# A change to a kernel

A Trainium2 kernel in raw Bass. Each change is traced through the code before it is run; then its result is given, and at the end why.

## The inputs

From the reference program:

~~~python
D_MODEL = 2048
BATCH = 1
SEQ = 256
DEPTH = 1
ATTN_HEADS = 8
HEAD_DIM = 128
ATTN_WIDTH = ATTN_HEADS * HEAD_DIM
CONV_WIDTH = D_MODEL // 2
CONV_K = 3
MOBA_BLOCK = 256
MOBA_TOP_K = 3
QUERY_CHUNK = 64
D_FF = 4 * D_MODEL
PLE_DIM = 256
RMS_EPS = 1e-6
IN_SIZES = (ATTN_WIDTH, ATTN_WIDTH, ATTN_WIDTH, CONV_WIDTH, CONV_WIDTH, CONV_WIDTH, D_MODEL, D_MODEL)
IN_COLS = sum(IN_SIZES)
N_MIXERS = 2
N_META = 16
CONV_WIDTH_2 = 31
HEAD_DIM_2 = 64
N_HEADS = D_MODEL // HEAD_DIM_2
N_KV_HEADS = N_HEADS // 8
GROUP = N_HEADS // N_KV_HEADS
WINDOW = 128
BLOCK = 128
N_BUCKETS = 32
MAX_DISTANCE = 128
D_FF_2 = ((8 * D_MODEL + 3 * 256 - 1) // (3 * 256)) * 256
QKV_WIDTH = (N_HEADS + 2 * N_KV_HEADS) * HEAD_DIM_2
LN_EPS = 1e-5
NEG_INF = -1e30
_drawn_inputs = setup_inputs
def setup_inputs(seed=0):
    out = dict(first_inputs(seed))
    for name, value in second_inputs(seed + 1).items():
        if name != "x":
            out[name + "_2"] = value
    return out
def setup_inputs(seed=0):
    import zlib
    import numpy as np
    out = dict(_drawn_inputs(seed))
    spreads = {}
    factors = {'g_q': 8.0,
     'g_k': 8.0,
     'g_ple': 8.0,
     'conv_b_in_2': 4.461,
     'conv_b_dw_2': 2.784,
     'conv_ln_g_2': 4.317,
     'conv_ln_b_2': 4.998,
     'conv_b_out_2': 3.063,
     'norm_mix_pre_2': 4.579,
     'norm_mix_post_2': 5.173,
     'norm_ffn_pre_2': 4.368,
     'norm_ffn_post_2': 6.367}
    for name, (base, spread) in spreads.items():
        noise = np.random.default_rng([zlib.crc32(name.encode()), seed]).standard_normal(out[name].shape)
        drawn = base * np.exp(spread * noise) if base else spread * noise
        out[name] = jnp.asarray(drawn.astype(out[name].dtype))
    for name, factor in factors.items():
        out[name] = (out[name] * factor).astype(out[name].dtype)
    return out
~~~

## The kernel

This version passes the check below. Parts that the changes do not touch are left out, as marked.

~~~python
# ... lines 1 to 3 stand in the diff
F32 = mybir.dt.float32
F32R = mybir.dt.float32r
ALU = mybir.AluOpType
ACT = mybir.ActivationFunctionType
AX_X = mybir.AxisListType.X
ds = bass.ds
P = 128
D = 2048
T = 256
KT = D // P
# ... lines 14 to 18 left out
META = 16
TM = T + META
TAPS2 = 31
FF2 = 5632
RMS_EPS, LN_EPS = 1e-6, 1e-5
SCALE = HD ** -0.5
NEG = -1e30
RING = 4
UNIT = 1024
HPW = 256
# ... lines 29 to 35 stand in the diff
CENTRE_TILES = 4
FIRST_CENTRED = 14
WIDE = 512
LAST_UNITS = 6
XSLOTS = 4
# ... lines 41 to 48 left out
    at, hp, unit = {}, 0, 0
    for name, n, per in sizes:
        at[name] = (hp, unit)
# ... lines 52 to 54 left out
def two_block_kernel(nc, io, out):
    at, _, UNITS = plan()
    with ExitStack() as ctx:
        def sb(name, shape, dt=F32, where=ctx):
            return where.enter_context(nc.sbuf_tensor(name, shape, dt))
        def sem(name):
            return ctx.enter_context(nc.semaphore(name))
        r = sb("r", [P, KT, T])
        A = sb("A", [P, KT, 2 * TM], F32R)
# ... lines 64 to 67 left out
        work = sb("work", [P, 12804])
        cross = sb("cross", [P, 2, T])
        s = sb("s", [P, 2, 2, TM])
        sq = sb("sq", [P, 2 * T])
        acc = sb("acc", [P, 2 * T])
        var = sb("var", [P, 2 * T])
        root = sb("root", [P, 2 * T])
        rstd = sb("rstd", [P, TM])
        ident = sb("ident", [P, P])
        ones_r = sb("ones_r", [P, P], F32R)
        three = sb("three", [P, 1])
        gv = sb("gv", [P, 2, P])
        taps2 = sb("taps2", [P, KT, TAPS2])
# ... lines 81 to 90 left out
        gp = ctx.enter_context(nc.psum_tensor("gp", [P, 4, 512], F32))
        xp = ctx.enter_context(nc.psum_tensor("xp", [P, 4, 512], F32))
        ones = ones_r[:].bitcast(F32)
# ... lines 94 to 119 left out
        cin2 = area(0, KT, LEN2)
        V = area(KT * LEN2, KT, T)
        U = area(KT * LEN2 + KT * T, KT, T)
        F = area(0, KT, T)
        FT = work[:, 0:2 * D].rearrange("p (a d) -> p a d", a=2)
        GT = r[:].rearrange("p k t -> p (k t)").rearrange("p (a d) -> p a d", a=2)
        wide_gain = work[:, KT * T + 2 * D + T * 2:KT * T + 3 * D + T * 2]
        square_sums = taps2[:, 0, 0:10].rearrange("p (a n) -> p a n", a=2)
# ... lines 128 to 130 left out
        centre, minus_centre = var[:, T:2 * T], xp[:, 1, 0:T]
        tile_squares = [root, cross[:].rearrange("p m t -> p (m t)")]
# ... lines 133 to 139 stand in the diff
            i = n - (UNITS - 2) if isinstance(n, int) else -1
# ... lines 141 to 147 left out
        tok = small
        def by_token(bank):
            return xp[:, bank, T:T + 8].rearrange("p (a t) -> p a t", t=2)
# ... lines 151 to 153 left out
        vec["b_in"], vec["b_dw"], vec["ln_g"], vec["ln_b"] = (0, 48), (0, 80), (0, 96), (0, 112)
# ... lines 155 to 160 stand in the diff
            return sum(DVE_END - first_tap(k) for k in range(i))
        def col(name, i):
            half, c = vec[name]
            return gv[:, half, ds(c + i, 1)]
        loaded = [sem(f"loaded{i}") for i in range(RING)]
        hi_ready, lo_ready, unit_used = sem("hi_ready"), sem("lo_ready"), sem("unit_used")
        cross_out, evacuated = sem("cross_out"), sem("evacuated")
# ... lines 168 to 174 left out
        stat_ready, var_ready, root_ready = sem("stat_ready"), sem("var_ready"), sem("root_ready")
        inverse_ready = sem("inverse_ready")
        newton, rstd_ready = sem("newton"), sem("rstd_ready")
        r_updated, r_hi, r_ready = sem("r_updated"), sem("r_hi"), sem("r_ready")
# ... lines 179 to 195 left out
        c2_normed, c2_sig, c2_pad = sem("c2_normed"), sem("c2_sig"), sem("c2_pad")
        tap_done, v_ready, last_halves = sem("tap_done"), sem("v_ready"), sem("last_halves")
        diag_ready, diag_last_ready, pe_tapped = sem("diag_ready"), sem("diag_last_ready"), sem("pe_tapped")
        seeded = sem("seeded")
        first_added, centre_sum, centre_ready, bias_ready = (sem("first_added"), sem("centre_sum"), sem("centre_ready"),
                                                             sem("bias_ready"))
# ... lines 202 to 223 stand in the diff
                                       "w_ple_proj", "conv_w_in_2", "conv_w_out_2", "ffn_w_gate_2", "ffn_w_up_2",
# ... lines 225 to 227 left out
        def _(sp):
            def load(n, slot, src, first=False):
                if not first:
                    sp.wait_ge(lo_ready, n - RING + 1)
                dst = stage[:, slot, :].rearrange("p (k n) -> p k n", k=src.shape[1])
                sp.dma_start(dst, src).then_inc(loaded[slot], 16)
# ... lines 234 to 277 left out
            with sp.Fori(0, 4) as rnd:
# ... lines 279 to 282 left out
                with sp.Fori(0, 4) as it:
                    for j in range(2):
                        for u in range(4):
# ... lines 286 to 297 stand in the diff
                if rnd == 0:
# ... lines 299 to 305 stand in the diff
                    for j in range(2):
# ... lines 307 to 309 left out
            def store(t, c, signal, n):
                sp.wait_ge(signal, n)
                sp.dma_start(out.rearrange("b (a p) d -> p (b a) d", p=P)[:, t, WIDE * c:WIDE * c + WIDE],
                             GT[:, t, WIDE * c:WIDE * c + WIDE]).then_inc(stored, 16)
            for c in range(4):
# ... lines 315 to 322 stand in the diff
            def step(hp, j, n0, M, kt0=0, units=4, slot0=0, ready=None, after=None, single=False, hi_first=False, mid=None):
                for u in range(units):
# ... lines 325 to 356 left out
            def body(phase, it, M, ready, hooks=None, kt0=0, single=False, hi_first=False, mid=None):
                hp0, n0 = at[phase]
                for j in range(2):
                    after = {u - 4 * j: f for u, f in (hooks or {}).items() if u // 4 == j}
                    step(hp0 + 2 * it + j, j, n0 + 8 * it + 4 * j, M, kt0, ready=ready, after=after,
                         single=single and j == 0, hi_first=hi_first, mid=mid if j == 0 else None)
# ... lines 363 to 395 left out
            def column_sums(k):
                pe.wait_ge(acc_ready, 9 * (k + 1))
                nc.tensor.matmul(xp[:, 0, 0:T], ones, acc[:, 0:T], start=True, stop=False)
                nc.tensor.matmul(xp[:, 0, 0:T], ones, acc[:, T:2 * T], start=False, stop=True).then_inc(stat_ready, 1)
# ... lines 400 to 407 left out
            def spread(n, o):
                for t in range(2):
                    pe.wait_ge(diag_made, 2 * n + t + 1)
                    done = nc.tensor.matmul(o[:, t * P:t * P + P], ones, token_diag[:, t * P:t * P + P], start=True, stop=True)
                done.then_inc(rstd_spread, 1)
            def keep_busy(n, bank):
                for _ in range(n):
                    nc.tensor.matmul(bank[:, 0:P], ones, ones, start=True, stop=True)
# ... lines 416 to 549 left out
            def conv2(i, j, after=None):
                hp0, n0 = at["conv2"]
                for u in range(4):
# ... lines 553 to 563 stand in the diff
                        nc.tensor.matmul(o, hi, A[:, kt, TM:2 * TM], start=False, stop=False)
                        done = nc.tensor.matmul(o, lo, A[:, kt, 0:TM], start=False, stop=last)
                    done.then_inc(unit_used, 1)
# ... lines 567 to 592 left out
            with pe.Fori(4, 7) as half:
                conv2(2 * half, 0, {1: [taps(2 * half - 1, 1)]})
# ... lines 595 to 601 stand in the diff
            for a in range(PE_LAST):
                t = DVE_LAST + a
                done = nc.tensor.matmul(xp[:, 3, 0:T], diag_last[:, a, :], cin2[:, KT - 1, t:t + T],
                                        start=(a == 0), stop=(a == PE_LAST - 1))
# ... lines 606 to 622 stand in the diff
            pe.wait_ge(acc_ready, 45)
            token_sums(0, lambda t: 3 * t, [acc[:, 0:T], acc[:, T:2 * T]])
            keep_busy(2, gp[:, 0, :])
            pe.wait_ge(half_squared, 1)
# ... lines 627 to 637 stand in the diff
                hi, lo = unit_homes(n, slot)
# ... lines 639 to 655 left out
            def turn_r(t):
                for k in range(KT):
                    done = nc.tensor.transpose(xp[:, k // 4, k % 4 * P:k % 4 * P + P], r[:, k, t * P:t * P + P], ident[:])
                done.then_inc(r_turned, 1)
# ... lines 660 to 666 stand in the diff
            with pe.Fori(0, 2) as it:
# ... lines 668 to 689 left out
        def _(act):
# ... lines 691 to 699 left out
            def take_cross(hp, j, units_done, waited=None, bias=None):
                act.wait_ge(*(waited or (unit_used, units_done)))
                act.wait_ge(evacuated, XSLOTS + hp)
                if bias is None:
                    nc.scalar.activation(cross[:], gp[:, 2 * j:2 * j + 2, T:2 * T], ACT.Copy).then_inc(cross_out, 1)
                else:
                    for m in range(2):
                        last = nc.scalar.activation(cross[:, m, :], gp[:, 2 * j + m, T:2 * T], ACT.Identity, bias=bias(m))
                    last.then_inc(cross_out, 1)
# ... lines 709 to 720 left out
                pass
# ... lines 722 to 735 stand in the diff
                else:
                    act.wait_ge(acc_ready, 9 * k + h + 2)
                for m in range(2):
                    t = src[:, ds(2 * h + m, 1), :]
                    last = nc.scalar.activation(t, t, ACT.Copy, scale=col(gain, 2 * h + m))
# ... lines 741 to 930 left out
            def gates(i):
                act.wait_ge(c2_normed, i + 1)
                nc.scalar.activation(s[:, i % 2, 0, :], gp[:, 2 * (i % 2) + 1, 0:TM], ACT.Sigmoid,
                                     bias=col("b_in", KT + i)).then_inc(c2_sig, 1)
# ... lines 935 to 944 left out
            def bias_minus_centre(i):
                if i > FIRST_CENTRED:
                    act.wait_ge(tap_done, taps_before(i - 1) + 1)
                nc.scalar.activation(minus_centre, centre, ACT.Identity, scale=-1.0, bias=col("b_dw", i)).then_inc(bias_ready, 1)
            def seed(i):
                act.wait_ge(evacuated, XSLOTS + at["conv2"][0] + i + 1)
                if i >= 2:
# ... lines 952 to 957 stand in the diff
                    act.wait_ge(ln_sq_added, h - 1)
                nc.scalar.activation(tile_squares[h % 2].rearrange("p (m t) -> p m t", m=2), V[:, 2 * h:2 * h + 2, :],
                                     ACT.Square).then_inc(ln_sq, 1)
# ... lines 961 to 967 left out
            for i in range(16):
# ... lines 969 to 983 left out
# ... lines 984 to 1005 stand in the diff
                    take_hi(n0 + i, n0 // RING + i // RING, i % RING)
            def silu(kt, o):
                nc.scalar.activation(o, V[:, kt, :], ACT.Silu, scale=col("ln_g", kt), bias=col("ln_b", kt)).then_inc(ln_silu, 1)
# ... lines 1009 to 1043 left out
            take_hi(n + RING, q + 1, 0)
# ... lines 1045 to 1051 stand in the diff
                nc.scalar.activation(cross[:, m, :], gp[:, 2 + m, T:2 * T], ACT.Identity,
                                     bias=col("b_out", 14 + m)).then_inc([half_crossed, cross_out][m], 1)
            for m in range(2):
                act.wait_ge(*[(half_added, 1), (evacuated, XSLOTS + hp0 + 8)][m])
# ... lines 1056 to 1063 stand in the diff
                nc.scalar.activation(part(A, 0, m, 1), r[:, m:m + 1, :], ACT.Copy, scale=col("ffn_pre", m)).then_inc(r_hi, 1)
# ... lines 1065 to 1077 left out
            def glu_sigmoid(c, gate):
                act.wait_ge(glu_normed, c + 1)
                nc.scalar.activation(root[:].rearrange("p (m t) -> p m t", m=2), gate, ACT.Sigmoid).then_inc(glu_sig, 1)
            def glu_high(c, it, gate):
                act.wait_ge(glu_mul, 2 * c + 2)
                nc.scalar.activation(B[:, ds(2 * it, 2), 0:T], gate, ACT.Copy).then_inc(glu_hi, 1)
            def glu(rnd, it, hp_done=0, units=None):
                def tail(it, j):
                    if j == 1:
                        glu_sigmoid(hp_done + it, s[:, 0, :, 0:T])
                        glu_high(hp_done + it, it, s[:, 0, :, 0:T])
                body(f"glu{rnd}", it, tail, units)
            hp0, n0 = at["glu0"]
            for u in range(3):
# ... lines 1092 to 1106 stand in the diff
                n0 = at[f"back{rnd}"][1]
# ... lines 1108 to 1130 left out
            def square(t, a, w, n, ready):
# ... lines 1132 to 1138 stand in the diff
                    square(t, WIDE * c, WIDE, 2 * c + t, (evacuated, XSLOTS + hp0 + c + 1))
            for i in range(4 * LAST_UNITS - RING):
# ... lines 1141 to 1160 stand in the diff
                dve.wait_ge(hi_ready, n + 1)
                hi, lo = unit_homes(n, slot)
                nc.vector.tensor_tensor(lo, stage[:, slot, :], hi.bitcast(F32), ALU.subtract).then_inc(lo_ready, 1)
# ... lines 1164 to 1183 left out
            def variance(k, n, eps):
# ... lines 1185 to 1190 left out
                nc.vector.tensor_tensor(t, y, y, ALU.mult).then_inc(newton, 1)
                dve.wait_ge(newton, 2 * k + 1)
                nc.vector.scalar_tensor_tensor(t, t, -1.0, v, ALU.mult, ALU.mult).then_inc(newton, 1)
# ... lines 1194 to 1211 stand in the diff
                    dve.wait_ge(r_hi, 2 * c0 + 2 * hp + m + 1)
                    nc.vector.scalar_tensor_tensor(part(M, 1, 2 * hp + m, 1, meta), r[:, ds(2 * hp + m, 1), :],
# ... lines 1214 to 1443 left out
            n2 = at["conv2"][1]
            def scaled_pair(i):
# ... lines 1446 to 1462 stand in the diff
                    o, x, w = bank[:, T - T * (t % 2):2 * T - T * (t % 2)], cin2[:, i, t:t + T], taps2[:, i, t:t + 1]
                    if t - 2 >= t0:
# ... lines 1465 to 1472 stand in the diff
            def both_sums(i, bank, n, signal):
# ... lines 1474 to 1510 stand in the diff
                dve.wait_ge(ln_hi, kt + n)
                nc.vector.tensor_tensor(part(A, 1, kt, n), o, part(A, 0, kt, n).bitcast(F32), ALU.subtract).then_inc(ln_ready, n)
# ... lines 1513 to 1538 left out
            for m in range(2):
                dve.wait_ge(*[(half_crossed, 1), (cross_out, hp0 + 8 - no_cross[0])][m])
# ... lines 1541 to 1551 stand in the diff
                nc.vector.tensor_tensor(u, u, post_rstd.unsqueeze(1).broadcast_to([P, 2, T]), ALU.mult).then_inc(post_normed, 1)
# ... lines 1553 to 1578 left out
            def glu_scale(c, four):
                nc.vector.tensor_tensor(four, four, by_rstd(4), ALU.mult).then_inc(glu_normed, 1)
                dve.wait_ge(glu_normed, c + 1)
                a, b = four[:, 0:2, :], four[:, 2:4, :]
                nc.vector.tensor_tensor(b, b, a, ALU.mult).then_inc(glu_mul, 1)
            def glu_product(c, four):
                dve.wait_ge(glu_mul, 2 * c + 1)
                dve.wait_ge(glu_sig, c + 1)
                a, b = four[:, 0:2, :], four[:, 2:4, :]
                nc.vector.tensor_tensor(a, b, root[:].rearrange("p (m t) -> p m t", m=2), ALU.mult).then_inc(glu_mul, 1)
            def glu_low(c, it, four):
                dve.wait_ge(glu_hi, c + 1)
                nc.vector.tensor_tensor(B[:, ds(2 * it, 2), T:2 * T], four[:, 0:2, :], B[:, ds(2 * it, 2), 0:T].bitcast(F32),
                                        ALU.subtract).then_inc(glu_ready, 1)
# ... lines 1593 to 1614 left out
            def back(rnd):
# ... lines 1616 to 1620 left out
                        add_panel(rnd, 2 * it + j, j, 8)
# ... lines 1622 to 1634 stand in the diff
            with dve.Fori(0, 8) as it:
# ... lines 1636 to 1659 left out
            def add_part(n, t, a, w, products):
# ... lines 1661 to 1679 stand in the diff
            def out_block(t, c, gained_by, signal):
                o = slice(WIDE * c, WIDE * c + WIDE)
                dve.wait_ge(part_gained, gained_by)
                nc.vector.scalar_tensor_tensor(GT[:, t, o], GT[:, t, o], tok[:, 3, t:t + 1], rt[:, t, o],
# ... lines 1684 to 1690 stand in the diff
            out_block(0, 3, 4, first_out)
# ... lines 1692 to 1700 stand in the diff
            nc.gpsimd.memset(ident[:], 0.0).then_inc(consts0, 1)
# ... lines 1702 to 1796 left out
            def take_lo(n, slot):
                pool.wait_ge(hi_ready, n + 1)
                nc.gpsimd.tensor_tensor(wlo[:, slot, :], stage[:, slot, :], whi[:, slot, :].bitcast(F32),
                                        ALU.subtract).then_inc(lo_ready, 1)
# ... lines 1801 to 1825 left out
            beside = {6: {0: [add_first]}, 7: {0: [lambda: take_centre(0)], 1: [lambda: take_centre(1)]},
                      8: {1: [lambda: take_centre(2)], 3: [lambda: add_sq(0)]}, 9: {3: [lambda: add_sq(1)]},
                      10: {0: [lambda: take_centre(3)], 3: [lambda: add_sq(2)]}, 11: {0: [lambda: add_v(3)], 3: [lambda: add_sq(3)]},
# ... lines 1829 to 1837 stand in the diff
# ... lines 1838 to 1842 left out
            nc.gpsimd.tensor_tensor(sq[:, 0:T], sq[:, 0:T], sq[:, T:2 * T], ALU.add).then_inc(ln_folded, 1)
            pool.wait_ge(v_ready, 15)
            pool.wait_ge(ln_folded, 2)
# ... lines 1846 to 1855 stand in the diff
            for h in range(7):
                pool.wait_ge(evacuated, XSLOTS + at["out2"][0] + h + 1)
# ... lines 1858 to 1863 stand in the diff
                nc.gpsimd.tensor_tensor(o, o, U[:, 2 * h:2 * h + 2, :], ALU.add).then_inc(r_updated, 1)
# ... lines 1865 to 1872 left out
            def take_gain(t, a, w, ready):
                pool.wait_ge(*ready)
                n = t.stop - t.start
                nc.gpsimd.tensor_tensor(GT[:, t, a:a + w], FT[:, t, a:a + w],
                                        wide_gain[:, a:a + w].unsqueeze(1).broadcast_to([P, n, w]), ALU.mult).then_inc(part_gained, 1)
# ... lines 1878 to 1888 stand in the diff
# ... lines 1889 to 1904 left out
~~~

## The check

Each version is built for the chip and then run in the instruction-level simulator with its race detector on. The run must end, and the outputs must be finite and agree with the reference within bounds. A version can fail by a data race, a semaphore race, a deadlock, NaN or inf, wrong values, a read of memory that it has not written, or a refusal by the build. The simulator fills memory that was never written with NaN and refuses most reads of bytes that still belong to an earlier tile. The race detector takes semaphore waits and drains, with what follows from them, as order. Queue order serves between TensorE's matmuls and transposes, except in the row-tile case below; on another engine it does not order a compute instruction's write after an earlier compute instruction's read, whatever the distance. It also counts as data races, when nothing orders them, two engines on one PSUM bank and 32-partition quadrant, reads included; two matmuls from different row tiles of one tiling mode into one bank and quadrant; and two Pool instructions in which different Q7 cores both read or both write the same 16 partitions, the cores being counted from each operand's start partition. A wait on an engine's compute instruction covers its earlier compute instructions. Most reads of SBUF or PSUM bytes last written under another tensor's name are refused, padding included.

## Change 1, to the kernel above

~~~diff
--- before.py
+++ after.py
@@ -1,3 +1,4 @@
+import math
 from contextlib import ExitStack
 import concourse.bass as bass
 from concourse import mybir
@@ -29,7 +30,7 @@
 PAD2 = TAPS2 - 1 - META
 LEN2 = PAD2 + META + T
 PE_TAPS = 2
-PE_LAST = 21
+PE_LAST = 22
 DVE_END = TAPS2 - PE_TAPS
 DVE_LAST = TAPS2 - PE_LAST
 REST = 15
@@ -133,7 +134,7 @@
         v_mean = sq[:, T:2 * T]
         ln_rstd = xp[:, 3, 0:T]
         rt = work[:, KT * T:KT * T + 2 * D].rearrange("p (a d) -> p a d", a=2)
-        table_ahead = work[:, 12800:12803]
+        table_ahead, minus_half = work[:, 12800:12803], work[:, 12803:12804]
         post_rstd = xp[:, 1, 0:T]
         token_diag = var[:, 0:T]
         def unit_homes(n, slot):
@@ -155,6 +156,8 @@
         for row, name in enumerate(["b_out", "mix_pre", "mix_post", "ffn_pre", "ffn_post"]):
             vec[name] = (1, 16 * row)
         vec["g_q"], vec["g_k"], vec["w_conv"] = (1, 80), (1, 81), (1, 82)
+        def unit_of_tile(u, last):
+            return (8 * (u % 2), 1 - u // 2) if last else (8 * (u // 2), u % 2)
         def first_tap(i):
             return 1 if i < FIRST_CENTRED else 0
         def taps_before(i):
@@ -202,22 +205,24 @@
         centred, ln_sq, ln_sq_added, ln_v_added, ln_folded = (sem("centred"), sem("ln_sq"), sem("ln_sq_added"),
                                                               sem("ln_v_added"), sem("ln_folded"))
         last_sum, mean_taken = sem("last_sum"), sem("mean_taken")
+        half_set = sem("half_set")
+        ln_var, rsqrt_made, stat_refined, stat_rstd = sem("ln_var"), sem("rsqrt_made"), sem("stat_refined"), sem("stat_rstd")
         mean_ready, ln_normed, ln_silu, ln_hi, ln_ready = (sem("mean_ready"), sem("ln_normed"), sem("ln_silu"),
                                                            sem("ln_hi"), sem("ln_ready"))
         last_sq, gained = sem("last_sq"), sem("gained")
         r_turned, rt_copied, gain_spread = sem("r_turned"), sem("rt_copied"), sem("gain_spread")
         panel_part, part_added, part_squared, part_gained = (sem("panel_part"), sem("part_added"), sem("part_squared"),
                                                              sem("part_gained"))
-        token_var, token_inverse, token_root, token_newton = sem("token_var"), sem("token_inverse"), sem("token_root"), sem("token_newton")
+        token_var, token_root, token_newton = sem("token_var"), sem("token_root"), sem("token_newton")
         sums_folded, mean_sq_taken, diag_made, rstd_spread = (sem("sums_folded"), sem("mean_sq_taken"), sem("diag_made"),
                                                              sem("rstd_spread"))
-        token_rstd, scaled = sem("token_rstd"), sem("scaled")
+        token_rstd = sem("token_rstd")
         post_normed, post_sq, post_gained = sem("post_normed"), sem("post_sq"), sem("post_gained")
         first_scaled, first_sum = sem("first_scaled"), sem("first_sum")
         half_crossed, half_added, half_squared = sem("half_crossed"), sem("half_added"), sem("half_squared")
         glu_normed, glu_sig, glu_mul, glu_hi, glu_ready = (sem("glu_normed"), sem("glu_sig"), sem("glu_mul"),
                                                            sem("glu_hi"), sem("glu_ready"))
-        first_out, second_out, pool_out, stored = sem("first_out"), sem("second_out"), sem("pool_out"), sem("stored")
+        first_out, second_out, stored = sem("first_out"), sem("second_out"), sem("stored")
         def tiles(w):
             return w.rearrange("o (k p) n -> p (o k) n", p=P)
         W = {n: tiles(io[n]) for n in ("w_in", "w_attn_out", "w_conv_out", "w_o", "w_up", "w_down", "w_ple_gate",
@@ -286,12 +291,16 @@
                             load(at["down0"][1] + 64 * rnd + 8 * it + 4 * j + u, u,
                                  W["w_down"][:, ds(rnd * KT + 4 * u, 4), ds(it * (2 * HPW) + j * HPW, HPW)])
             panels("gate", W["w_ple_gate"], 4, 0)
-            with sp.Fori(0, 8) as it:
+            def tile_units(it, j, last=False):
+                for u in range(4):
+                    k0, half = unit_of_tile(u, last)
+                    load(at["conv2"][1] + 8 * it + 4 * j + u, u,
+                         W["conv_w_in_2"][:, k0:k0 + 8, ds((2 * it + j) * P + half * D, P)])
+            with sp.Fori(0, 7) as it:
                 for j in range(2):
-                    for u in range(4):
-                        k0 = 8 * (u // 2)
-                        load(at["conv2"][1] + 8 * it + 4 * j + u, u,
-                             W["conv_w_in_2"][:, k0:k0 + 8, ds((2 * it + j) * P + (u % 2) * D, P)])
+                    tile_units(it, j)
+            tile_units(7, 0)
+            tile_units(7, 1, last=True)
             side_by_side("out2", W["conv_w_out_2"], 0, W["conv_w_out_2"], HPW)
             panels("out2", W["conv_w_out_2"], 4, 0, first_it=1)
             for rnd, n in enumerate((8, 8, 6)):
@@ -299,7 +308,7 @@
                     side_by_side("glu0", W["ffn_w_gate_2"], 0, W["ffn_w_up_2"], 0)
                 pairs(f"glu{rnd}", W["ffn_w_gate_2"], rnd * D, W["ffn_w_up_2"], rnd * D, n, first_it=rnd == 0)
                 if rnd == 0:
-                    sp.wait_ge(var_ready, 7)
+                    sp.wait_ge(var_ready, 5)
                     sp.dma_start(wide_gain, io["norm_ffn_post_2"].broadcast_to([P, D])).then_inc(gain_spread, 16)
                 n0 = at[f"back{rnd}"][1]
                 with sp.Fori(0, 2) as it:
@@ -315,8 +324,8 @@
                 store(0, c, first_out, c + 1)
             store(1, 0, second_out, 1)
             store(1, 1, second_out, 2)
-            store(1, 2, pool_out, 1)
-            store(1, 3, second_out, 3)
+            store(1, 2, second_out, 3)
+            store(1, 3, second_out, 4)
             sp.wait_ge(stored, 16 * 8)
         @block.tensor
         def _(pe):
@@ -553,11 +562,12 @@
                     pe.wait_ge(lo_ready, n0 + 4 * i + u + 1)
                     if u == 0:
                         pe.wait_ge(evacuated, XSLOTS + hp0 + i - 1)
-                    o = gp[:, 2 * j + u % 2, 0:TM]
+                    k0, half = unit_of_tile(u, isinstance(i, int) and i == 15)
+                    o = gp[:, 2 * j + half, 0:TM]
                     for k in range(8):
-                        kt = 8 * (u // 2) + k
+                        kt = k0 + k
                         first, last = kt == 0, kt == KT - 1
-                        if u % 2 == 0:
+                        if half == 0:
                             pe.wait_ge(r_ready, 32 + kt + 1)
                         hi, lo = whi[:, u, k * P:k * P + P], wlo[:, u, k * P:k * P + P]
                         nc.tensor.matmul(o, hi, A[:, kt, 0:TM], start=first, stop=False)
@@ -595,7 +605,7 @@
                 conv2(2 * half + 1, 1, {1: [taps(2 * half, 0)]})
             conv2(14, 0, {1: [taps(13, 1)]})
             conv2(15, 1, {1: [taps(14, 0, seed=False)]})
-            keep_busy(9, gp[:, 1, :])
+            keep_busy(7, gp[:, 1, :])
             pe.wait_ge(evacuated, XSLOTS + at["conv2"][0] + 16)
             pe.wait_ge(diag_last_ready, PE_LAST)
             pe.wait_ge(v_ready, 14)
@@ -606,17 +616,17 @@
             done.then_inc(pe_tapped, 1)
             pe.wait_ge(centre_ready, 1)
             pe.wait_ge(ln_folded, 4)
-            nc.tensor.matmul(xp[:, 0, 0:T], ones, acc[:, 0:T], start=True, stop=False)
             token_sums(2, lambda t: 2 * t, [acc])
             token_sums(2, lambda t: 4 + 2 * t, [sq])
             pe.wait_ge(v_ready, 16)
             token_sums(2, lambda t: 2 * t + 1, [V[:, KT - 1, :]])
             pe.wait_ge(ln_sq, 9)
             token_sums(2, lambda t: 4 + 2 * t + 1, [cross[:, 1, :]]).then_inc(stat_ready, 1)
+            nc.tensor.matmul(xp[:, 0, 0:T], ones, acc[:, 0:T], start=True, stop=False)
             nc.tensor.matmul(xp[:, 0, 0:T], ones, V[:, KT - 1, :], start=False, stop=True).then_inc(last_sum, 1)
+            keep_busy(2, gp[:, 3, :])
+            spread(0, ln_rstd)
             keep_busy(4, gp[:, 3, :])
-            spread(0, ln_rstd)
-            keep_busy(5, gp[:, 3, :])
             side_by_side("out2", A, (ln_ready, 0))
             with pe.Fori(1, 4) as it:
                 body("out2", it, A, (ln_ready, 0, 4))
@@ -627,11 +637,11 @@
             token_sums(0, lambda t: 3 * t + 1, [root[:, 0:T]])
             pe.wait_ge(last_sq, 1)
             token_sums(0, lambda t: 3 * t + 2, [root[:, T:2 * T]]).then_inc(stat_ready, 1)
+            keep_busy(3, gp[:, 0, :])
+            spread(1, post_rstd)
             keep_busy(4, gp[:, 0, :])
-            spread(1, post_rstd)
-            keep_busy(6, gp[:, 0, :])
             side_by_side("glu0", A, (r_ready, 48))
-            body("glu0", 1, A, (r_ready, 48, 4), {1: [lambda: column_sums(5)]})
+            body("glu0", 1, A, (r_ready, 48, 4), {4: [lambda: column_sums(5)]})
             with pe.Fori(2, 8) as it:
                 body("glu0", it, A, (r_ready, 48, 4))
             def products(o, n, slot, kt, k, t, a, w, last):
@@ -660,7 +670,7 @@
             with pe.Fori(0, 2) as it:
                 for j in range(2):
                     down_panel(0, 2 * it + j, j, 8)
-            pe.wait_ge(var_ready, 7)
+            pe.wait_ge(var_ready, 5)
             turn_r(0)
             with pe.Fori(0, 8) as it:
                 body("glu1", it, A, (r_ready, 48, 4))
@@ -722,14 +732,6 @@
             def root_of(k):
                 act.wait_ge(inverse_ready, k + 1)
                 nc.scalar.activation(root[:, 0:T], root[:, 0:T], ACT.Sqrt).then_inc(root_ready, 1)
-            def root_of_tokens(k, bank):
-                act.wait_ge(inverse_ready, k + 1)
-                nc.scalar.activation(tok[:, 2, :], by_token(bank)[:, 2, :], ACT.Sqrt).then_inc(root_ready, 1)
-            def diagonal_of_tokens(k):
-                act.wait_ge(rstd_ready, k + 1)
-                for t in range(2):
-                    nc.scalar.activation(token_diag[:, t * P:t * P + P], ident[:], ACT.Copy,
-                                         scale=tok[:, 3, t:t + 1]).then_inc(diag_made, 1)
             def apply_gain(src, gain, k, h, done):
                 if isinstance(h, int) and h == 7:
                     act.wait_ge(last_sq, done)
@@ -952,6 +954,9 @@
                     act.wait_ge(v_ready, i - 1)
                 nc.scalar.activation(xp[:, 2 + i % 2, T:2 * T], cin2[:, i, 0:T], ACT.Identity, scale=taps2[:, i, 0:1],
                                      bias=col("b_dw", i)).then_inc(seeded, 1)
+            def second_seed():
+                act.wait_ge(evacuated, XSLOTS + at["conv2"][0] + 16)
+                nc.scalar.activation(gp[:, 0, 0:T], cin2[:, KT - 1, 1:1 + T], ACT.Copy, scale=taps2[:, KT - 1, 1:2]).then_inc(seeded, 1)
             def squares_of_v(h):
                 act.wait_ge(centred, h + 1)
                 if h >= 2:
@@ -984,22 +989,21 @@
                 diagonals(i)
                 for h in squares_at.get(i, ()):
                     squares_of_v(h)
+                if i == 15:
+                    gates(15)
                 hi(2)
                 if i >= 1:
                     last_diagonals(min(2 * i - 2, PE_LAST), min(2 * i, PE_LAST))
                 if i == 15:
-                    gates(15)
                     bias_minus_centre(15)
+                    second_seed()
                 hi(3)
             squares_of_v(6)
             last_squares_of_v(14)
-            nc.scalar.activation(table_ahead[:, 1:2], ones_r[:, 0:1].bitcast(F32), ACT.Sqrt)
+            nc.scalar.activation(table_ahead[:, 2:3], ones_r[:, 0:1].bitcast(F32), ACT.Silu)
             last_squares_of_v(15)
             act.wait_ge(last_sum, 1)
             nc.scalar.activation(v_mean, xp[:, 0, 0:T], ACT.Copy, scale=1.0 / D).then_inc(mean_ready, 1)
-            root_of_tokens(4, 3)
-            diagonal_of_tokens(4)
-            nc.scalar.activation(table_ahead[:, 2:3], ones_r[:, 0:1].bitcast(F32), ACT.Silu)
             def hi_of(phase, *which):
                 n0 = at[phase][1]
                 for i in which:
@@ -1045,7 +1049,6 @@
             take_hi(n + RING + 1, q + 1, 1)
             apply_gain(U, "mix_post", 4, 6, 1)
             take_hi(n + RING + 2, q + 1, 2)
-            nc.scalar.activation(table_ahead[:, 1:2], ones_r[:, 0:1].bitcast(F32), ACT.Sqrt)
             act.wait_ge(unit_used, n + 4)
             act.wait_ge(evacuated, XSLOTS + hp0 + 7)
             for m in range(2):
@@ -1056,8 +1059,6 @@
                 nc.scalar.activation(root[:, m * T:m * T + T], U[:, KT - 2 + m, :],
                                      ACT.Square).then_inc([half_squared, last_sq][m], 1)
             take_hi(n + RING + 3, q + 1, 3)
-            root_of_tokens(5, 1)
-            diagonal_of_tokens(5)
             apply_gain(U, "mix_post", 4, 7, 1)
             for m in range(2):
                 act.wait_ge(first_sum, m + 1)
@@ -1092,15 +1093,15 @@
                 hi_of("glu0", 6 + u)
                 post_squares(2 * u)
                 post_squares(2 * u + 1)
+            take_cross(hp0, 0, n0 + 7)
             hi_of("glu0", 9)
-            take_cross(hp0, 0, n0 + 7)
             post_squares(6)
             hi_of("glu0", 10)
             post_squares(7)
             take_cross(hp0 + 1, 1, n0 + 8)
             hi_of("glu0", 11)
-            glu(0, 1, units={2: [lambda: root_of(6)], 5: [lambda: glu_sigmoid(0, F[:, 0:2, :])],
-                             6: [lambda: glu_high(0, 0, F[:, 0:2, :])]})
+            glu(0, 1, units={5: [lambda: root_of(4)], 6: [lambda: glu_sigmoid(0, F[:, 0:2, :])],
+                             7: [lambda: glu_high(0, 0, F[:, 0:2, :])]})
             with act.Fori(2, 8) as it:
                 glu(0, it)
             def converting(rnd):
@@ -1132,7 +1133,7 @@
                 act.wait_ge(*ready)
                 if n >= 2:
                     act.wait_ge(part_squared, n - 1)
-                nc.scalar.activation([acc, sq][n % 2][:, 0:w], FT[:, t, a:a + w], ACT.Square,
+                nc.scalar.activation([acc, sq][n % 2][:, 0:w], FT[:, t, a:a + w], ACT.Square, scale=2.0 / math.sqrt(D),
                                      accum_out=square_sums[:, t, n // 2 if n < 8 else 4:(n // 2 if n < 8 else 4) + 1]).then_inc(part_squared, 1)
             def panel_squares(c):
                 for t in range(2):
@@ -1141,20 +1142,10 @@
                 take_hi(n0 + RING + i, n0 // RING + 1 + i // RING, i % RING)
                 if i in (9, 15):
                     panel_squares(i // LAST_UNITS - 1)
-            nc.scalar.activation(table_ahead[:, 0:1], ones_r[:, 0:1].bitcast(F32), ACT.Sqrt)
             panel_squares(2)
-            def token_sqrt(t):
-                act.wait_ge(token_inverse, t + 1)
-                nc.scalar.activation(tok[:, 1, t:t + 1], tok[:, 1, t:t + 1], ACT.Sqrt).then_inc(token_root, 1)
             square(0, 3 * WIDE, WIDE, 6, (part_added, 1))
-            token_sqrt(0)
             square(1, 3 * WIDE, T, 7, (part_added, 2))
             square(1, 3 * WIDE + T, T, 8, (part_added, 3))
-            token_sqrt(1)
-            act.wait_ge(token_rstd, 2)
-            act.wait_ge(part_gained, 3)
-            o = GT[:, 1, 2 * WIDE:3 * WIDE]
-            nc.scalar.activation(o, o, ACT.Copy, scale=tok[:, 3, 1:2]).then_inc(scaled, 1)
         @block.vector
         def _(dve):
             def take_lo(n, slot):
@@ -1194,18 +1185,18 @@
                 dve.wait_ge(newton, 2 * k + 2)
                 nc.vector.scalar_tensor_tensor(t, t, 3.0, y, ALU.add, ALU.mult).then_inc(rstd_ready, 1)
                 dve.wait_ge(rstd_ready, k + 1)
-            def token_newton_step(k, n, bank):
-                w, v, inverse = (by_token(bank)[:, i, :] for i in range(3))
+            def rstd_of_tokens(n, value, eps, w, factor):
                 y = tok[:, 2, :]
-                dve.wait_ge(var_ready, k + 1)
-                nc.vector.reciprocal(inverse, v).then_inc(inverse_ready, 1)
-                dve.wait_ge(root_ready, k + 1)
-                nc.vector.scalar_tensor_tensor(w, v, -1.0, y, ALU.mult, ALU.mult).then_inc(newton, 1)
-                dve.wait_ge(newton, 2 * k + 1)
-                nc.vector.tensor_tensor(w, w, y, ALU.mult).then_inc(newton, 1)
-                dve.wait_ge(newton, 2 * k + 2)
-                nc.vector.scalar_tensor_tensor(tok[:, 3, :], w, 3.0, y, ALU.add, ALU.mult).then_inc(rstd_ready, 1)
-                dve.wait_ge(rstd_ready, k + 1)
+                dve.wait_ge(rsqrt_made, n + 1)
+                nc.vector.scalar_tensor_tensor(w, y, -1.0, y, ALU.mult, ALU.mult).then_inc(stat_refined, 1)
+                dve.wait_ge(stat_refined, 2 * n + 1)
+                nc.vector.scalar_tensor_tensor(w, value, eps, w, ALU.add, ALU.mult).then_inc(stat_refined, 1)
+                dve.wait_ge(stat_refined, 2 * n + 2)
+                nc.vector.scalar_tensor_tensor(tok[:, 3, :], w, 3.0, y, ALU.add, ALU.mult).then_inc(stat_rstd, 1)
+                dve.wait_ge(stat_rstd, n + 1)
+                for t in range(2):
+                    nc.vector.tensor_scalar(token_diag[:, t * P:t * P + P], ident[:], tok[:, 3, t:t + 1], factor,
+                                            ALU.mult, ALU.mult).then_inc(diag_made, 1)
                 dve.wait_ge(rstd_spread, n + 1)
             def lo_of_r(c0, M, gain, hp, meta=0):
                 for m in range(2):
@@ -1446,17 +1437,22 @@
                 dve.wait_ge(unit_used, n2 + 4 * i + 4)
                 g = gp[:, 2 * (i % 2):2 * (i % 2) + 2, 0:TM]
                 nc.vector.tensor_tensor(g, g, rstd[:].unsqueeze(1).broadcast_to([P, 2, TM]), ALU.mult).then_inc(c2_normed, 1)
+            def scaled_half(half, units, n):
+                dve.wait_ge(unit_used, n2 + 4 * 15 + units)
+                g = gp[:, 2 + half, 0:TM]
+                nc.vector.tensor_tensor(g, g, rstd[:], ALU.mult).then_inc(c2_normed, 1)
             def gated(i):
                 dve.wait_ge(c2_sig, i + 1)
+                if i == 15:
+                    dve.wait_ge(c2_normed, 17)
                 nc.vector.scalar_tensor_tensor(cin2[:, i, PAD2:LEN2], gp[:, 2 * (i % 2), 0:TM], col("b_in", i),
                                                s[:, i % 2, 0, :], ALU.add, ALU.mult).then_inc(evacuated, 1)
-            def taps(i, a, b, bank, n=DVE_END, pe_first=True):
+            def taps(i, a, b, bank, n=DVE_END):
                 t0, done = first_tap(i), taps_before(i)
                 last_odd = n - 1 - n % 2
                 if a == t0:
                     dve.wait_ge(evacuated, XSLOTS + at["conv2"][0] + i + 1)
-                    if pe_first:
-                        dve.wait_ge(pe_tapped, i + 1)
+                    dve.wait_ge(pe_tapped, i + 1)
                     if i >= FIRST_CENTRED:
                         dve.wait_ge(bias_ready, i - FIRST_CENTRED + 1)
                 for t in range(a, b):
@@ -1465,8 +1461,6 @@
                         dve.wait_ge(tap_done, done + t - 2 - t0 + 1)
                     if t == 0:
                         nc.vector.scalar_tensor_tensor(o, x, w, minus_centre, ALU.mult, ALU.add).then_inc(tap_done, 1)
-                    elif t == 1 and not pe_first:
-                        nc.vector.tensor_scalar(o, x, w, None, ALU.mult).then_inc(tap_done, 1)
                     else:
                         nc.vector.scalar_tensor_tensor(V[:, i, :] if t == last_odd else o, x, w, o,
                                                        ALU.mult, ALU.add).then_inc(tap_done, 1)
@@ -1474,37 +1468,56 @@
                 dve.wait_ge(tap_done, taps_before(i) + n - first_tap(i))
                 nc.vector.tensor_tensor(V[:, i, :], bank[:, T:2 * T], V[:, i, :], ALU.add).then_inc(signal, 1)
             for i in range(16):
-                scaled_pair(i)
-                if i >= 1:
+                if i < 15:
+                    scaled_pair(i)
+                    if i >= 1:
+                        taps(i - 1, REST, REST + 2, xp[:, 2 + (i - 1) % 2, :])
+                    gated(i)
+                else:
+                    scaled_half(0, 4, 17)
+                    gated(i)
                     taps(i - 1, REST, REST + 2, xp[:, 2 + (i - 1) % 2, :])
-                gated(i)
                 if i >= 1:
                     taps(i - 1, REST + 2, DVE_END, xp[:, 2 + (i - 1) % 2, :])
                     both_sums(i - 1, xp[:, 2 + (i - 1) % 2, :], DVE_END, v_ready)
-                if i < 15:
+                if i < 14:
                     taps(i, first_tap(i), REST, xp[:, 2 + i % 2, :])
+                elif i == 14:
+                    taps(14, 0, REST // 2, xp[:, 2, :])
+                    scaled_half(1, 2, 16)
+                    taps(14, REST // 2, REST, xp[:, 2, :])
             no_cross[0] = 16
-            last = gp[:, 0, :]
-            taps(15, 0, DVE_LAST, last, DVE_LAST, pe_first=False)
-            both_sums(15, last, DVE_LAST, last_halves)
+            last, done = gp[:, 0, :], taps_before(15)
+            dve.wait_ge(bias_ready, 2)
+            dve.wait_ge(seeded, 15)
+            last_odd = DVE_LAST - 1 - DVE_LAST % 2
+            for t in (0, *range(2, DVE_LAST)):
+                o, x, w = last[:, T - T * (t % 2):2 * T - T * (t % 2)], cin2[:, KT - 1, t:t + T], taps2[:, KT - 1, t:t + 1]
+                if t >= 2 and t != 3:
+                    dve.wait_ge(tap_done, done + max(t - 2, 1))
+                nc.vector.scalar_tensor_tensor(V[:, KT - 1, :] if t == last_odd else o, x, w, o if t else minus_centre,
+                                               ALU.mult, ALU.add).then_inc(tap_done, 1)
+            dve.wait_ge(tap_done, done + DVE_LAST - 1)
+            nc.vector.tensor_tensor(V[:, KT - 1, :], last[:, T:2 * T], V[:, KT - 1, :], ALU.add).then_inc(last_halves, 1)
             dve.wait_ge(last_halves, 1)
             dve.wait_ge(pe_tapped, 16)
             nc.vector.tensor_tensor(V[:, KT - 1, :], xp[:, 3, 0:T], V[:, KT - 1, :], ALU.add).then_inc(v_ready, 1)
             dve.wait_ge(stat_ready, 5)
-            mean_sq, v = tok[:, 0, :], by_token(3)[:, 1, :]
+            mean_sq, v = tok[:, 0, :], tok[:, 1, :]
             nc.vector.tensor_reduce(tok[:, 0:2, :], xp[:, 2, 0:8].rearrange("p (b t a) -> p b t a", b=2, t=2), AX_X,
                                     ALU.add).then_inc(sums_folded, 1)
             dve.wait_ge(sums_folded, 1)
             nc.vector.scalar_tensor_tensor(mean_sq, mean_sq, 4.0 / D ** 2, mean_sq, ALU.mult, ALU.mult).then_inc(mean_sq_taken, 1)
             dve.wait_ge(mean_sq_taken, 1)
-            nc.vector.scalar_tensor_tensor(v, tok[:, 1, :], 4.0 / D, mean_sq, ALU.mult, ALU.subtract).then_inc(var_ready, 1)
-            token_newton_step(4, 0, 3)
+            nc.vector.scalar_tensor_tensor(v, tok[:, 1, :], 4.0 / D, mean_sq, ALU.mult, ALU.subtract).then_inc(ln_var, 1)
+            dve.wait_ge(ln_var, 1)
+            rstd_of_tokens(0, v, 0.0, mean_sq, 1.0)
             def lo_of(phase, *which):
                 for i in which:
                     take_lo(at[phase][1] + i, i % RING)
             def ln_scale(kt, n):
                 v = V[:, kt:kt + n, :]
-                dve.wait_ge(mean_taken, kt // 2 + 1)
+                dve.wait_ge(mean_taken, kt + 1 if kt < 2 else kt // 2 + 2)
                 nc.vector.tensor_tensor(v, v, ln_rstd.unsqueeze(1).broadcast_to([P, n, T]), ALU.mult).then_inc(ln_normed, 1)
             def ln_low(kt, o):
                 n = o.shape[1]
@@ -1541,11 +1554,10 @@
                 nc.vector.tensor_tensor(U[:, KT - 2 + m, :], gp[:, 2 + m, 0:T], cross[:, m, :],
                                         ALU.add).then_inc([half_added, evacuated][m], 1)
             dve.wait_ge(stat_ready, 6)
-            total, v = tok[:, 0, :], by_token(1)[:, 1, :]
+            total = tok[:, 0, :]
             nc.vector.tensor_reduce(total, xp[:, 0, 0:6].rearrange("p (t a) -> p t a", a=3), AX_X, ALU.add).then_inc(sums_folded, 1)
             dve.wait_ge(sums_folded, 2)
-            nc.vector.tensor_scalar(v, total, 4.0 / D, 4.0 * RMS_EPS, ALU.mult, ALU.add).then_inc(var_ready, 1)
-            token_newton_step(5, 1, 1)
+            rstd_of_tokens(1, total, D * RMS_EPS, tok[:, 1, :], 0.5 * math.sqrt(D))
             def post_scale(h):
                 u = U[:, 2 * h:2 * h + 2, :]
                 dve.wait_ge(gained, h + 1)
@@ -1622,13 +1634,13 @@
                 no_cross[0] += 4
             first = F[:, 0:4, :]
             hp0 = at["glu0"][0]
-            lo_of("glu0", 6, 7, 8, 9)
+            lo_of("glu0", 6, 7, 8)
             add_up(hp0, 0, first[:, 0:2, :])
-            lo_of("glu0", 10)
+            lo_of("glu0", 9, 10)
             add_up(hp0 + 1, 1, first[:, 2:4, :])
             lo_of("glu0", 11)
-            glu(0, 1, units={2: [lambda: variance(6, 6, RMS_EPS)], 4: [lambda: glu_scale(0, first)],
-                             5: [lambda: glu_product(0, first)], 6: [lambda: glu_low(0, 0, first)]})
+            glu(0, 1, units={5: [lambda: variance(4, 6, RMS_EPS)], 6: [lambda: glu_scale(0, first)],
+                             7: [lambda: glu_product(0, first), lambda: glu_low(0, 0, first)]})
             with dve.Fori(2, 8) as it:
                 glu(0, it)
             back(0)
@@ -1661,19 +1673,15 @@
                 dve.wait_ge(panel_part, n)
                 o = FT[:, t, a:a + w]
                 nc.vector.tensor_tensor(o, o, products, ALU.add).then_inc(part_added, 1)
-            v, y, w = ([tok[:, i, t:t + 1] for t in range(2)] for i in range(3))
+            total, y, w = ([tok[:, i, t:t + 1] for t in range(2)] for i in range(3))
             def token_scale(t, n):
                 dve.wait_ge(part_squared, n)
-                nc.vector.tensor_reduce(w[t], square_sums[:, t, 0:4 + t], AX_X, ALU.add).then_inc(token_var, 1)
-                dve.wait_ge(token_var, 2 * t + 1)
-                nc.vector.tensor_scalar(v[t], w[t], 4.0 / D, 4.0 * RMS_EPS, ALU.mult, ALU.add).then_inc(token_var, 1)
-                dve.wait_ge(token_var, 2 * t + 2)
-                nc.vector.reciprocal(y[t], v[t]).then_inc(token_inverse, 1)
-            def token_refine(t):
+                nc.vector.tensor_reduce(total[t], square_sums[:, t, 0:4 + t], AX_X, ALU.add).then_inc(token_var, 1)
+                dve.wait_ge(token_var, t + 1)
                 dve.wait_ge(token_root, t + 1)
-                nc.vector.tensor_tensor(w[t], y[t], y[t], ALU.mult).then_inc(token_newton, 1)
+                nc.vector.scalar_tensor_tensor(w[t], y[t], -1.0, y[t], ALU.mult, ALU.mult).then_inc(token_newton, 1)
                 dve.wait_ge(token_newton, 2 * t + 1)
-                nc.vector.scalar_tensor_tensor(w[t], w[t], -1.0, v[t], ALU.mult, ALU.mult).then_inc(token_newton, 1)
+                nc.vector.scalar_tensor_tensor(w[t], total[t], 4.0 * RMS_EPS, w[t], ALU.add, ALU.mult).then_inc(token_newton, 1)
                 dve.wait_ge(token_newton, 2 * t + 2)
                 nc.vector.scalar_tensor_tensor(tok[:, 3, t:t + 1], w[t], 3.0, y[t], ALU.add, ALU.mult).then_inc(token_rstd, 1)
                 dve.wait_ge(token_rstd, t + 1)
@@ -1684,7 +1692,6 @@
                                                ALU.mult, ALU.add).then_inc(signal, 1)
             add_part(1, 0, 3 * WIDE, WIDE, gp[:, 2, :])
             token_scale(0, 7)
-            token_refine(0)
             dve.wait_ge(rt_copied, 2)
             for c in range(3):
                 out_block(0, c, c + 1, first_out)
@@ -1692,9 +1699,9 @@
             add_part(2, 1, 3 * WIDE, T, gp[:, 3, 0:T])
             add_part(3, 1, 3 * WIDE + T, T, gp[:, 0, 0:T])
             token_scale(1, 9)
-            token_refine(1)
             out_block(1, 0, 1, second_out)
             out_block(1, 1, 2, second_out)
+            out_block(1, 2, 3, second_out)
             out_block(1, 3, 6, second_out)
         @block.gpsimd
         def _(pool):
@@ -1829,9 +1836,11 @@
                       12: {0: [lambda: take_centre(4)], 3: [lambda: add_v(4)]}, 13: {3: [lambda: add_sq(4)]},
                       14: {0: [lambda: take_centre(5)], 3: [lambda: add_v(5)]}, 15: {1: [lambda: add_sq(5)]}}
             nc.gpsimd.memset(sq[:], LN_EPS * D / (2 * P))
+            nc.gpsimd.memset(minus_half, -0.5).then_inc(half_set, 1)
             for i in range(16):
                 for u in range(RING):
-                    take_lo(n0 + RING + 4 * i + u, u)
+                    if i < 15 or u < 3:
+                        take_lo(n0 + RING + 4 * i + u, u)
                     for f in beside.get(i, {}).get(u, ()):
                         f()
             take_centre(6)
@@ -1846,10 +1855,16 @@
             nc.gpsimd.tensor_tensor(acc[:, 0:T], acc[:, 0:T], V[:, KT - 2, :], ALU.add).then_inc(ln_folded, 1)
             pool.wait_ge(ln_sq, 8)
             nc.gpsimd.tensor_tensor(sq[:, 0:T], sq[:, 0:T], cross[:, 0, :], ALU.add).then_inc(ln_folded, 1)
+            take_lo(n0 + RING + 63, 3)
+            def rsqrt_of(value, eps, o, signal, *ready):
+                pool.wait_ge(*ready)
+                nc.gpsimd.tensor_tensor(o, value, minus_half.broadcast_to([P, o.shape[-1]]), ALU.pow).then_inc(signal, 1)
+            pool.wait_ge(half_set, 1)
+            rsqrt_of(tok[:, 1, :], 0.0, tok[:, 2, :], rsqrt_made, ln_var, 1)
             pool.wait_ge(mean_ready, 1)
-            for h in range(8):
-                if h == 2:
-                    pool.wait_ge(newton, 9)
+            for kt in range(2):
+                nc.gpsimd.tensor_tensor(V[:, kt, :], V[:, kt, :], v_mean, ALU.subtract).then_inc(mean_taken, 1)
+            for h in range(1, 8):
                 v = V[:, 2 * h:2 * h + 2, :]
                 nc.gpsimd.tensor_tensor(v, v, v_mean.unsqueeze(1).broadcast_to([P, 2, T]), ALU.subtract).then_inc(mean_taken, 1)
             clear(5)
@@ -1858,6 +1873,7 @@
                 add_squares(4, h, U[:, 2 * h:2 * h + 2, :], 32, 2 if h == 6 else 1)
             pool.wait_ge(lo_ready, at["glu0"][1] + RING - 1)
             take_lo(at["glu0"][1] + RING - 1, RING - 1)
+            rsqrt_of(tok[:, 0, :], D * RMS_EPS, tok[:, 2, :], rsqrt_made, sums_folded, 2)
             for h in range(1, 8):
                 pool.wait_ge(post_normed, h)
                 o = r[:, 2 * h:2 * h + 2, :]
@@ -1878,11 +1894,10 @@
             for c in range(3):
                 take_gain(slice(0, 2), WIDE * c, WIDE, (evacuated, XSLOTS + hp0 + c + 1))
             take_gain(slice(0, 1), 3 * WIDE, WIDE, (part_added, 1))
+            rsqrt_of(tok[:, 0, 0:1], 4.0 * RMS_EPS, tok[:, 1, 0:1], token_root, token_var, 1)
             take_gain(slice(1, 2), 3 * WIDE, T, (part_added, 2))
             take_gain(slice(1, 2), 3 * WIDE + T, T, (part_added, 3))
-            pool.wait_ge(scaled, 1)
-            o = GT[:, 1, 2 * WIDE:3 * WIDE]
-            nc.gpsimd.tensor_tensor(o, o, rt[:, 1, 2 * WIDE:3 * WIDE], ALU.add).then_inc(pool_out, 1)
+            rsqrt_of(tok[:, 0, 1:2], 4.0 * RMS_EPS, tok[:, 1, 1:2], token_root, token_var, 2)
 _INS = ["x", "p", "g_mix", "w_in", "g_q", "g_k", "w_conv", "w_attn_out", "w_conv_out", "w_o", "g_mlp", "w_up", "w_down",
         "g_ple", "w_ple_gate", "w_ple_proj", "meta_tokens_2", "conv_w_in_2", "conv_b_in_2", "conv_w_dw_2", "conv_b_dw_2",
         "conv_ln_g_2", "conv_ln_b_2", "conv_w_out_2", "conv_b_out_2", "norm_mix_pre_2", "norm_mix_post_2",
~~~

### Trace

1. Hunks in order.
- `math` import; `PE_LAST` 21→22, so `DVE_LAST` becomes 9.
- `minus_half = work[:, 12803:12804]`; `unit_of_tile`.
- Semaphores: `half_set`, `ln_var`, `rsqrt_made`, `stat_refined`, `stat_rstd` added; `token_inverse`, `scaled`, `pool_out` dropped.
- SP: tile 15 of conv2 loads its units in another order; `var_ready` 7→5; stores use `second_out`.
- PE: conv2 halves, `keep_busy` counts, column sum moved after the token sums, `column_sums(5)` at unit 4, `var_ready` 5.
- ACT: token roots and diagonals removed, `second_seed` added, `gates(15)` earlier, glu hooks later, scaled squares.
- DVE: `rstd_of_tokens`, `scaled_half`, rewritten taps of tile 15, hooks moved, `token_scale` merged.
- Pool: `minus_half` memset, one `take_lo` later, `rsqrt_of` by pow, first mean subtraction split.

2. Tap counts. DVE and the ACT seed take taps 0 to 8, PE takes t = 9+a for a = 0..21, so 9..30: 31 taps in all. `last_diagonals(min(2i-2,22), min(2i,22))` gives (20,22) at i=11 and empty ranges after, 22 diagonals, matching `diag_last_ready, PE_LAST`. The storage of `diag_last` is left out.

3. Units of tile 15. `unit_of_tile(u, True)` gives (0,1), (8,1), (0,0), (8,0). SP and PE use the same function. Gate half 1 goes to bank gp 3 in units 0 and 1, with start at kt 0 and stop at kt 15; half 0 goes to gp 2. Tiles 0..14 keep (0,0),(0,1),(8,0),(8,1). SP runs tiles 0..13 in the loop, then 14 and 15. `r_ready` is already past by tile 15.

4. `c2_normed`. Tiles 0..14 give 15; `scaled_half(1, 2, 16)` gives 16 and `scaled_half(0, 4, 17)` gives 17. Does half 1 touch a bank PE still writes? It waits for `unit_used` n2+62, after which PE writes gp 2 and the taps of xp 2. `gates(15)` waits 16 and reads gp 3. `gated(15)` waits `c2_sig` 16 and `c2_normed` 17, then reads gp 2. No bank has two users.

5. Can `gates(15)` before `hi(2)` lock? It needs DVE through `taps(14, 0, 7)`, which needs `pe_tapped` 15, from PE after unit 1 of tile 15. Those weights were converted in iteration 14. `bias_ready` 1 belongs to tile 14. `bias_minus_centre(15)` needs only tap 0 of tile 14. `second_seed` needs evacuated for tile 15, from `gated(15)`, whose sigmoid is already issued. No cycle.

6. Tile 15 on DVE. `taps_before(15)` = 14·28+29 = 421. The order is t = 0,2,3,...,8, making increments 1..8.
- t=2 waits 1 (tap 0); t=3 reads the seed, covered by `seeded` 15; t=4 waits 2 (tap 2); t=5 waits 3 (tap 3); t=6 waits 4; t=7 waits 5 and writes V since `last_odd` = 7; t=8 waits 6.
- The close waits 8 = `DVE_LAST - 1`. All match.
- Does anything order the read of `cin2[15]` now that the evacuated wait is gone? `second_seed` waits for it and `seeded` carries it. Seeds are 0..13 (tile 14 uses `seed=False`), plus one, 15, although the calling lines are left out.
- The seed writes gp 0; PE's `keep_busy(7, gp[:, 1, :])` is in bank 1. Each instruction has one PSUM tensor input.

7. The late `take_lo(n0 + RING + 63, 3)`. Could a later DVE `lo_ready` increment pass it? DVE's next conversion follows `rstd_of_tokens`, which waits `rsqrt_made` 1. Pool issues that after the take_lo, and a wait covers the earlier instruction. The count stays in order.

8. LN statistics. PE's token sums end in xp 2 with `stat_ready`; the column sum then goes to xp 0, while DVE reads xp 2. `acc` stays intact until Pool's clear, which follows `mean_ready`, hence `last_sum`. v = 4(var+eps) because sq was seeded with LN_EPS. y = v^-0.5, and y(3−v·y²) = 2y = rstd; factor 1.0 fits.

9. Is `eps` used in `rsqrt_of`? No: the pow takes the bare value. The Newton step adds eps, `nc.vector.scalar_tensor_tensor(w, value, eps, w, ALU.add, ALU.mult)`, so the start is off by about eps/(2v), and the result only by its square. For RMS: total^-0.5·2·0.5·sqrt(D) = 1/sqrt(mean). For the last norm `scale=2.0 / math.sqrt(D)` inside Square makes 4·mean, and 4·RMS_EPS matches. The scale is applied before the function, as the Trainium skill's ScalarE page says.

10. Hazards on `tok`. LN: Pool reads tok 1 after `ln_var`; DVE overwrites tok 0 after it too. RMS: Pool reads tok 0 after `sums_folded` 2, DVE writes tok 1 after `rsqrt_made` 2. tok 3 is rewritten only after `rstd_spread` 1, which follows both diagonals. `token_diag` is rewritten after the same wait. `diag_made` counts 1..4 from DVE alone.

11. `minus_half`. Work is 12804 wide; cin2, V, U end at 12768 and `table_ahead` at 12803, so column 12803 is free in the printed layout. Pool writes it and waits `half_set` 1 before its first read. Earlier areas in the first block are left out. The operands of pow are all SBUF; whether GpSimd takes pow in tensor_tensor, the Trainium skill does not say.

12. Mean subtraction. `mean_taken`: kt 0→1, kt 1→2, h=1→3, h=7→9. `ln_scale` waits kt+1 for 0 and 1, then kt//2+2: kt=2→3, kt=14→9. A call `ln_scale(0, 2)` would wait too little; the calls are left out, and the branch for kt=1 points to single calls.

13. Renumbered sequence k. The token statistics leave `var_ready`, `inverse_ready`, `root_ready`, `newton` and `rstd_ready`, so the glu variance becomes k=4: waits 5, and newton 9 and 10. `root_of(4)` and `var_ready` 5 in SP and PE agree. `stat_ready` still counts LN 5, post 6, columns 7, so the second argument 6 stays. The removed Pool wait `newton, 9` guarded no bytes that the printed lines show.

14. Glu hooks. PE column sums come after unit 4; DVE variance and ACT root at 5; scale and sigmoid at 6; product, high and low at 7. ACT's high waits `glu_mul` 2 from the product, DVE's low waits `glu_hi`; each producer is issued earlier. Sigmoid overwrites `root` after `glu_normed`, past the Newton reads. The swap of `take_cross` and hi 9 needs `unit_used` n0+7, whose lo DVE makes before `add_up`, so it closes.

15. The tail. `token_var` is 1 then 2, `token_root` 1 then 2. Pool's first pow follows `part_gained` 4, whose producer waits only `part_added` 1. `second_out` goes 1..4 for c = 0..3, matching the stores; out_block(1,2) waits `part_gained` 3. `apply_gain` of the last pair follows its own squares by `last_sq`.

16. Weighing. No printed line yields a fault. The riskiest new access is the tap-3 read of the ACT seed in gp 0, closed by `dve.wait_ge(seeded, 15)`. Residual doubt lies in pow on Pool, the size of `diag_last`, and unseen waits on renumbered semaphores. The forecast is a pass.

Verdict before the run: it passes the check (chance of passing: 80 in 100).

### Result

The version passed the check.

## Why change 1 passed

A near version was refused by the build:

~~~text
AssertionError: tensor_scalar on nc.gpsimd: op0=add and op1=pow must each be one of bypass, add, subtract, mult, max, min, is_equal, is_gt, is_ge, is_le, is_lt, the Pool engine's TENSOR_SCALAR op set (neuron-cc: NCC_IXCG966 "Instruction engine check failed (Pool)"; a bit-vector op pair is a Vector-engine-only form there, NCC_IBIR766). not_equal and the bit-vector ops run on nc.vector.tensor_scalar; divide, pow, mod and abs_max on neither engine's tensor_scalar
  line 1914, in kernel: two_block_kernel(nc, io, out)
  line 1705, in two_block_kernel: @block.gpsimd
  line 1860, in _: rsqrt_of(tok[:, 1, :], 0.0, tok[:, 2, :], rsqrt_made, ln_var, 1)
[cut]
~~~

From that version to this one:

~~~diff
--- before.py
+++ after.py
@@ -135,5 +135,5 @@
         ln_rstd = xp[:, 3, 0:T]
         rt = work[:, KT * T:KT * T + 2 * D].rearrange("p (a d) -> p a d", a=2)
-        table_ahead = work[:, 12800:12803]
+        table_ahead, minus_half = work[:, 12800:12803], work[:, 12803:12804]
         post_rstd = xp[:, 1, 0:T]
         token_diag = var[:, 0:T]
@@ -206,4 +206,5 @@
                                                               sem("ln_v_added"), sem("ln_folded"))
         last_sum, mean_taken = sem("last_sum"), sem("mean_taken")
+        half_set = sem("half_set")
         ln_var, rsqrt_made, stat_refined, stat_rstd = sem("ln_var"), sem("rsqrt_made"), sem("stat_refined"), sem("stat_rstd")
         mean_ready, ln_normed, ln_silu, ln_hi, ln_ready = (sem("mean_ready"), sem("ln_normed"), sem("ln_silu"),
@@ -1836,4 +1837,5 @@
                       14: {0: [lambda: take_centre(5)], 3: [lambda: add_v(5)]}, 15: {1: [lambda: add_sq(5)]}}
             nc.gpsimd.memset(sq[:], LN_EPS * D / (2 * P))
+            nc.gpsimd.memset(minus_half, -0.5).then_inc(half_set, 1)
             for i in range(16):
                 for u in range(RING):
@@ -1857,5 +1859,6 @@
             def rsqrt_of(value, eps, o, signal, *ready):
                 pool.wait_ge(*ready)
-                nc.gpsimd.tensor_scalar(o, value, eps, -0.5, ALU.add, ALU.pow).then_inc(signal, 1)
+                nc.gpsimd.tensor_tensor(o, value, minus_half.broadcast_to([P, o.shape[-1]]), ALU.pow).then_inc(signal, 1)
+            pool.wait_ge(half_set, 1)
             rsqrt_of(tok[:, 1, :], 0.0, tok[:, 2, :], rsqrt_made, ln_var, 1)
             pool.wait_ge(mean_ready, 1)
~~~

The riskiest place is the reciprocal square root of the token statistics, which moved to Pool from a reciprocal on VectorE and a Sqrt on ScalarE. It takes one pow per statistic, and Pool's tensor_scalar does not accept pow. The near version wrote `nc.gpsimd.tensor_scalar(o, value, eps, -0.5, ALU.add, ALU.pow)`. The build stopped at the first `rsqrt_of` call because `op1=pow` is outside the Pool TENSOR_SCALAR op set. That rule comes from the message.

This version issues `nc.gpsimd.tensor_tensor(o, value, minus_half.broadcast_to([P, o.shape[-1]]), ALU.pow)`, and the pass shows that the build accepts that form. The exponent now has to lie in memory. In the second block it has its own column, `work[:, 12803:12804]`, the last of 12804. It is set by `memset(minus_half, -0.5).then_inc(half_set, 1)` and guarded by `pool.wait_ge(half_set, 1)` before the first use.

The sum with eps is no longer part of the Pool instruction. The values stay right because the DVE refinement still adds it: `scalar_tensor_tensor(w, value, eps, w, ALU.add, ALU.mult)`. The start is therefore slightly off, and one Newton step leaves only a second-order error. For LayerNorm eps is already in `sq`, so 0.0 is passed.

A version without the `half_set` wait is not run.

On a chip. No chip run of this version is shown, and a pass in the simulator leaves that open.

The trace in hindsight. The forecast was right. Step 11 decided it: it found the column, the writer and the wait of `minus_half`, but left the legality of pow on Pool open. The pass settles that doubt for tensor_tensor, while the near version's message refuses pow in tensor_scalar. Step 9 explained why the bare value suffices. Steps 2, 6, 11 and 12 rested partly on left-out lines: the storage of `diag_last`, the calls that seed, the earlier areas of `work`, and the calls of `ln_scale`. The pass speaks for all four.

To carry over. When a reciprocal square root moves to Pool, check the operation against the op set of the exact instruction form, since pow was refused in tensor_scalar and accepted in tensor_tensor. Then check that the exponent operand has its own bytes, a writer and a wait, and that any eps dropped from it is still added in the refinement.
